# Forget-gate projection packed into one weight tile (high and low halves), and first-pair query/key high parts written by the Scalar engine

A Trainium2 kernel in raw Bass, reviewed for correctness before it was run.

## The reference

~~~python
import jax, jax.numpy as jnp
from jax import lax
import numpy as np
D_MODEL = 1024
BATCH = 1
SEQ = 512
DEPTH = 1
HEAD_DIM = 64
N_HEADS_SB = 8
N_HEADS_FOX = 8
D_SB = N_HEADS_SB * HEAD_DIM
D_FOX = N_HEADS_FOX * HEAD_DIM
D_FF = 2816
CONV_WIDTH = 3
Q_BLOCK = 128
LN_EPS = 1e-5
DEEPNORM_ALPHA = (2.0 * DEPTH) ** 0.25
DEEPNORM_BETA = (8.0 * DEPTH) ** -0.25
FORGET_BIAS_MEAN = 3.0
SPLIT_SIZES = (D_SB, D_SB, D_SB, D_FOX, D_FOX, D_FOX, N_HEADS_FOX, D_MODEL, D_MODEL)
SPLIT_POINTS = tuple(int(v) for v in np.cumsum(SPLIT_SIZES)[:-1])
N_IN = int(sum(SPLIT_SIZES))
kernel_name = 'hybrid_stickbreak_fox_convglu_deepnorm'
def layer_norm(x, g, b):
    xf = x.astype(jnp.float32)
    mean = jnp.mean(xf, axis=-1, keepdims=True)
    var = jnp.mean(jnp.square(xf - mean), axis=-1, keepdims=True)
    y = (xf - mean) * lax.rsqrt(var + LN_EPS)
    return (y * g.astype(jnp.float32) + b.astype(jnp.float32)).astype(x.dtype)
def split_heads(t, n_heads):
    b, s, _ = t.shape
    return t.reshape(b, s, n_heads, HEAD_DIM).transpose(0, 2, 1, 3)
def merge_heads(t):
    b, h, s, d = t.shape
    return t.transpose(0, 2, 1, 3).reshape(b, s, h * d)
def stick_breaking_attention(q, k, v):
    seq = q.shape[2]
    scale = HEAD_DIM ** -0.5
    outs = []
    for i in range(seq // Q_BLOCK):
        end = (i + 1) * Q_BLOCK
        qb = q[:, :, i * Q_BLOCK:end]
        kb, vb = k[:, :, :end], v[:, :, :end]
        z = jnp.einsum('bhqd,bhkd->bhqk', qb, kb).astype(jnp.float32) * scale
        q_pos = jnp.arange(i * Q_BLOCK, end)
        k_pos = jnp.arange(end)
        strict = k_pos[None, :] < q_pos[:, None]
        log_beta = jax.nn.log_sigmoid(z)
        log_one_minus = jnp.where(strict, jax.nn.log_sigmoid(-z), 0.0)
        suffix = lax.cumsum(log_one_minus, axis=3, reverse=True) - log_one_minus
        weights = jnp.where(strict, jnp.exp(log_beta + suffix), 0.0)
        outs.append(jnp.einsum('bhqk,bhkd->bhqd', weights.astype(vb.dtype), vb))
    return jnp.concatenate(outs, axis=2)
def forgetting_attention(q, k, v, cum_log_f):
    seq = q.shape[2]
    scale = HEAD_DIM ** -0.5
    outs = []
    for i in range(seq // Q_BLOCK):
        end = (i + 1) * Q_BLOCK
        qb = q[:, :, i * Q_BLOCK:end]
        kb, vb = k[:, :, :end], v[:, :, :end]
        c_q = cum_log_f[:, :, i * Q_BLOCK:end]
        c_k = cum_log_f[:, :, :end]
        z = jnp.einsum('bhqd,bhkd->bhqk', qb, kb).astype(jnp.float32) * scale
        z = z + c_q[..., :, None] - c_k[..., None, :]
        q_pos = jnp.arange(i * Q_BLOCK, end)
        k_pos = jnp.arange(end)
        causal = k_pos[None, :] <= q_pos[:, None]
        p = jax.nn.softmax(jnp.where(causal, z, -jnp.inf), axis=-1)
        outs.append(jnp.einsum('bhqk,bhkd->bhqd', p.astype(vb.dtype), vb))
    return jnp.concatenate(outs, axis=2)
def causal_depthwise_conv(u, w_conv, b_conv):
    seq = u.shape[1]
    u_pad = jnp.pad(u, ((0, 0), (CONV_WIDTH - 1, 0), (0, 0)))
    y = b_conv
    for tap in range(CONV_WIDTH):
        y = y + w_conv[tap] * u_pad[:, tap:tap + seq]
    return y
def setup_inputs(seed: int = 0) -> dict:
    key = jax.random.key(seed)
    ks = jax.random.split(key, 16)
    f32 = jnp.float32
    x = jax.random.normal(ks[0], (BATCH, SEQ, D_MODEL), f32)
    col_scale = np.ones((N_IN,), np.float32)
    bounds = (0,) + SPLIT_POINTS + (N_IN,)
    for idx in (2, 5):
        col_scale[bounds[idx]:bounds[idx + 1]] = DEEPNORM_BETA
    bias_offset = np.zeros((N_IN,), np.float32)
    bias_offset[bounds[6]:bounds[7]] = FORGET_BIAS_MEAN
    w_in = jax.random.normal(ks[1], (DEPTH, D_MODEL, N_IN), f32) * D_MODEL ** -0.5 * jnp.asarray(col_scale)
    b_in = 0.02 * jax.random.normal(ks[2], (DEPTH, N_IN), f32) + jnp.asarray(bias_offset)
    w_proj_sb = jax.random.normal(ks[3], (DEPTH, D_SB, D_MODEL), f32) * D_SB ** -0.5 * DEEPNORM_BETA
    w_proj_fox = jax.random.normal(ks[4], (DEPTH, D_FOX, D_MODEL), f32) * D_FOX ** -0.5 * DEEPNORM_BETA
    w_out = jax.random.normal(ks[5], (DEPTH, D_MODEL, D_MODEL), f32) * D_MODEL ** -0.5 * DEEPNORM_BETA
    ln1_g = 1.0 + 0.02 * jax.random.normal(ks[6], (DEPTH, D_MODEL), f32)
    ln1_b = 0.02 * jax.random.normal(ks[7], (DEPTH, D_MODEL), f32)
    w_up = jax.random.normal(ks[8], (DEPTH, D_MODEL, 2 * D_FF), f32) * D_MODEL ** -0.5
    w_conv = jax.random.normal(ks[9], (DEPTH, CONV_WIDTH, D_FF), f32) * CONV_WIDTH ** -0.5
    b_conv = 0.02 * jax.random.normal(ks[10], (DEPTH, D_FF), f32)
    w_down = jax.random.normal(ks[11], (DEPTH, D_FF, D_MODEL), f32) * D_FF ** -0.5 * DEEPNORM_BETA
    ln2_g = 1.0 + 0.02 * jax.random.normal(ks[12], (DEPTH, D_MODEL), f32)
    ln2_b = 0.02 * jax.random.normal(ks[13], (DEPTH, D_MODEL), f32)
    return {'x': x, 'w_in': w_in, 'b_in': b_in, 'w_proj_sb': w_proj_sb,
            'w_proj_fox': w_proj_fox, 'w_out': w_out, 'ln1_g': ln1_g, 'ln1_b': ln1_b,
            'w_up': w_up, 'w_conv': w_conv, 'b_conv': b_conv, 'w_down': w_down,
            'ln2_g': ln2_g, 'ln2_b': ln2_b}
def reference(x, w_in, b_in, w_proj_sb, w_proj_fox, w_out, ln1_g, ln1_b,
              w_up, w_conv, b_conv, w_down, ln2_g, ln2_b):
    for l in range(DEPTH):
        h = jnp.einsum('bsd,dn->bsn', x, w_in[l]) + b_in[l]
        q_sb, k_sb, v_sb, q_fx, k_fx, v_fx, f_logit, g_sb, g_fx = jnp.split(h, SPLIT_POINTS, axis=-1)
        o_sb = stick_breaking_attention(split_heads(q_sb, N_HEADS_SB),
                                        split_heads(k_sb, N_HEADS_SB),
                                        split_heads(v_sb, N_HEADS_SB))
        cum_log_f = lax.cumsum(jax.nn.log_sigmoid(f_logit.astype(jnp.float32)), axis=1)
        o_fx = forgetting_attention(split_heads(q_fx, N_HEADS_FOX),
                                    split_heads(k_fx, N_HEADS_FOX),
                                    split_heads(v_fx, N_HEADS_FOX),
                                    cum_log_f.transpose(0, 2, 1))
        y_sb = jnp.einsum('bse,ed->bsd', merge_heads(o_sb), w_proj_sb[l])
        y_fx = jnp.einsum('bse,ed->bsd', merge_heads(o_fx), w_proj_fox[l])
        merged = jax.nn.sigmoid(g_sb) * y_sb + jax.nn.sigmoid(g_fx) * y_fx
        mix = jnp.einsum('bsd,de->bse', merged, w_out[l])
        x = layer_norm(DEEPNORM_ALPHA * x + mix, ln1_g[l], ln1_b[l])
        u = jnp.einsum('bsd,df->bsf', x, w_up[l])
        u_gate, u_val = jnp.split(u, 2, axis=-1)
        a = jax.nn.gelu(causal_depthwise_conv(u_gate, w_conv[l], b_conv[l]), approximate=False) * u_val
        ffn = jnp.einsum('bsf,fd->bsd', a, w_down[l])
        x = layer_norm(DEEPNORM_ALPHA * x + ffn, ln2_g[l], ln2_b[l])
    return x
_drawn_inputs = setup_inputs
def setup_inputs(seed=0):
    import zlib
    import numpy as np
    out = dict(_drawn_inputs(seed))
    spreads = {}
    factors = {'ln1_b': 2.741, 'b_conv': 8.0, 'ln2_g': 2.892, 'ln2_b': 2.747}
    for name, (base, spread) in spreads.items():
        noise = np.random.default_rng([zlib.crc32(name.encode()), seed]).standard_normal(out[name].shape)
        drawn = base * np.exp(spread * noise) if base else spread * noise
        out[name] = __import__('jax').numpy.asarray(drawn.astype(out[name].dtype))
    for name, factor in factors.items():
        out[name] = (out[name] * factor).astype(out[name].dtype)
    return out
~~~

## The kernel before

This version passed the check below.

Parts that the change does not touch are left out, as marked.

~~~python
import concourse.bass as bass
from concourse import mybir
from contextlib import ExitStack
P = 128
D_MODEL = 1024
SEQ = 512
HEAD_DIM = 64
D_SB = 512
D_FOX = 512
N_FORGET = 8
D_FF = 2816
CONV_WIDTH = 3
LN_EPS = 1e-5
ALPHA = 2.0 ** 0.25
KB = D_MODEL // P
SB = SEQ // P
FB = D_FF // P
PAIRS = D_SB // P
HALVES = 2 * PAIRS
NG = 2 * KB
BIG = 1e30
N_F = KB
N_QK0 = N_F + 1
N_PAIR = N_QK0 + 4
# ... lines 25 to 37 left out
FILLS = fills_of_halves()
FIRST = [N_PAIR + sum(map(len, FILLS[:h])) for h in range(HALVES + 1)]
TAIL = HALVES - 1
# ... lines 41 to 54 left out
FILL_BANKS, MIXED_BANKS = banks_of_halves()
QK_BLOCK = {(h // 2 + 1, index): FIRST[h] + k for h in range(HALVES) for k, (kind, index) in enumerate(FILLS[h])
            if kind == "qk"}
N_MERGE = FIRST[HALVES]
N_UP = N_MERGE + KB
N_DOWN = N_UP + 2 * FB
N_BLOCKS = N_DOWN + FB
W_SLOTS = 4
RESIDENT = 5
COL_QK = 0
COL_G = COL_QK + 4 * PAIRS
COL_F = COL_G + NG
COL_CW = COL_F + 1
COL_CB = COL_CW + CONV_WIDTH * FB
COL_SEL = COL_CB + FB
COL_MASK = COL_SEL + 6
N_COLS = COL_MASK + N_FORGET
KEY_OFF = [0, 640, 1024, 512]
QUERY_OFF = [896, 1024, 512, 0]
FLAT = 1280
MASKED = ([(768, 2)], [(384, 1), (1152, 1)])
def layer(nc, xT, x_tok, w_stream, w_out, cols, rows, square, out):
    f32, f32r, bf16 = mybir.dt.float32, mybir.dt.float32r, mybir.dt.bfloat16
    ACT, ALU, AX = mybir.ActivationFunctionType, mybir.AluOpType, mybir.AxisListType
    ds = bass.ds
    K = 1024
# ... lines 81 to 98 left out
    oT_hi = at("oT_hi", [P, KB, SEQ], f32r, area_o)
    oT_lo = at("oT_lo", [P, KB, SEQ], f32r, area_o + 16 * K)
    x1T_hi = at("x1T_hi", [P, KB, SEQ], f32r, area_o)
    x1T_lo = at("x1T_lo", [P, KB, SEQ], f32r, area_o + 16 * K)
    xT_raw = at("xT_raw", [P, KB, SEQ], f32, area_g)
    f_e = at("f_e", [P, SEQ], f32, area_g + 16 * K)
    f_min = at("f_min", [P, SEQ], f32, area_g + 18 * K)
    f_log = at("f_log", [P, SEQ], f32, area_g + 20 * K)
    f_zero = at("f_zero", [P, SEQ], f32, area_g + 22 * K)
    f_cum = at("f_cum", [P, SEQ], f32, area_g)
    f_hi = at("f_hi", [P, SEQ], f32r, area_g + 26 * K)
    f_lo = at("f_lo", [P, SEQ], f32r, area_g + 28 * K)
    f_tmp = at("f_tmp", [P, SEQ], f32, area_g + 30 * K)
    g_all = at("g_all", [P, NG, SEQ], f32, area_g)
    x1 = at("x1", [P, SB, D_MODEL], f32, area_g)
    ln_rows = at("ln_rows", [P, 4, D_MODEL], f32, area_g + 16 * K)
    v_all = at("v_all", [P, SB, 1024], f32, area_a)
    sb_ql = [at("sb_ql0", [P, SEQ], f32r, area_a + 22 * K), at("sb_ql1", [P, SEQ], f32r, area_g + 24 * K)]
    k_lo = at("k_lo", [P, SEQ], f32r, area_a + 24 * K)
    sb_q = [at("sb_q0", [P, SEQ], f32r, area_a + 16 * K), at("sb_q1", [P, SEQ], f32r, area_a + 18 * K)]
    sb_k = [at("sb_k0", [P, SEQ], f32r, area_a + 20 * K), at("sb_k1", [P, SEQ], f32r, area_a + 26 * K)]
    fx_q = [at("fx_q0", [P, SEQ], f32r, area_c + 5952), at("fx_q1", [P, SEQ], f32r, area_g + 28 * K)]
    fx_k = [at("fx_k0", [P, SEQ], f32r, area_c + 5952 + 2 * K), at("fx_k1", [P, SEQ], f32r, area_g + 30 * K)]
    q_bias_rows = at("q_bias_rows", [P, 2, SEQ], f32r, area_a + 66 * K)
    k_bias_rows = at("k_bias_rows", [P, 2, SEQ], f32r, area_a + 28 * K)
# ... lines 124 to 162 left out
    assert COL_MASK + N_FORGET == N_COLS and 4 * N_COLS <= 576
    def plain(ap):
        return ap.bitcast(f32)
    with ExitStack() as ctx:
        ps = ctx.enter_context(nc.psum_tensor("ps", [P, 8 * 512], f32))
        def bank(i):
            return ps[:, 512 * i:512 * (i + 1)]
        SB_PS, FX_PS = 0, 3 * 512
        def sem(name):
            return ctx.enter_context(nc.semaphore(name))
# ... lines 173 to 177 left out
        wout_in = [sem(f"wout_in{k}") for k in range(KB)]
        last_in = [sem(f"last_in{k}") for k in range(RESIDENT)]
        tok_in = [sem(f"tok_in{s}") for s in range(SB)]
        stored = sem("stored")
        first_hi, warm_set = sem("first_hi"), sem("warm_set")
        hi_ready, lo_ready = sem("hi_ready"), sem("lo_ready")
        wout_hi_done, wout_split = sem("wout_hi_done"), sem("wout_split")
        block_done = sem("block_done")
        xhi_ready, xlo_ready = sem("xhi_ready"), sem("xlo_ready")
        const_ready = sem("const_ready")
        v_summed = sem("v_summed")
        v_ready = sem("v_ready")
        f_absed, f_exped, f_lned = sem("f_absed"), sem("f_exped"), sem("f_lned")
        f_mined, f_logged, f_cumed = sem("f_mined"), sem("f_logged"), sem("f_cumed")
        f_split, f_lo_done, f_part, f_ready = sem("f_split"), sem("f_lo_done"), sem("f_part"), sem("f_ready")
        block_read = sem("block_read")
        qk_hi_done, qk_split = sem("qk_hi_done"), sem("qk_split")
        v_hi_done, v_split = sem("v_hi_done"), sem("v_split")
        sel_ready = sem("sel_ready")
        sb_scored, sb_turned, sb_mixed = sem("sb_scored"), sem("sb_turned"), sem("sb_mixed")
        sb_absed, sb_relued, sb_exped, sb_lned = sem("sb_absed"), sem("sb_relued"), sem("sb_exped"), sem("sb_lned")
        sb_summed, sb_logged, sb_weighed = sem("sb_summed"), sem("sb_logged"), sem("sb_weighed")
        sb_w_hi, sb_w_split = sem("sb_w_hi"), sem("sb_w_split")
        fx_scored, fx_turned, fx_mixed = sem("fx_scored"), sem("fx_turned"), sem("fx_mixed")
        fx_maxed, fx_exped, fx_inverted, fx_normed = (sem("fx_maxed"), sem("fx_exped"), sem("fx_inverted"),
# ... lines 203 to 214 left out
        x1_turned, x1_hi_done, x1_split = sem("x1_turned"), sem("x1_hi_done"), sem("x1_split")
        cv_biased, cv_one, cv_done, gelu_done = sem("cv_biased"), sem("cv_one"), sem("cv_done"), sem("gelu_done")
        act_ready, a_hi_done, a_split = sem("act_ready"), sem("a_hi_done"), sem("a_split")
        STACK = 4 * 16
        N_RESIDENT = N_BLOCKS - RESIDENT
        FREE_MERGE = 4
        FREE_ACT = 2
        block = ctx.enter_context(nc.Block())
        def rows_of(e):
            return slice(HEAD_DIM * e, HEAD_DIM * (e + 1))
        def other_rows(e):
            return rows_of(1 - e)
        def v_of_pair(pair, b):
            return v_all[:, :, ds(pair * P + D_SB * b, P)].rearrange("p s (e d) -> p s e d", e=2)
        def a_slot(f):
            return f % W_SLOTS if f < FB - 1 else W_SLOTS
        @block.sync
        def _(sp):
            def load(n, slot):
                sp.dma_start(w_raw[:, slot, :], w_stream[ds(n, 1), :, :].rearrange("o p c -> p (o c)")
                             if not isinstance(n, int) else w_stream[n, :, :]).then_inc(raw_in[slot], 16)
            def load_x(k):
                sp.dma_start(xT_raw[:, k, :], xT[k, :, :]).then_inc(x_in[k], 16)
            sp.dma_start(xT_raw[:, 0, :], xT[0, :, :]).then_inc(x_in[0], 16)
            sp.dma_start(w_raw[:, 0, 0:512], w_stream[0, :, 0:512]).then_inc(first_in, 16)
            sp.dma_start(w_raw[:, 0, 512:1024], w_stream[0, :, 512:1024]).then_inc(raw_in[0], 16)
            for k in range(1, W_SLOTS):
                load_x(k)
                load(k, k)
            for k in range(W_SLOTS, KB):
                load_x(k)
            sp.dma_start(col[:], cols).then_inc(const_in, 16)
            sp.dma_start(ident[:], square[:, 0, :]).then_inc(const_in, 16)
            sp.dma_start(sq_raw[:], square).then_inc(const_in, 16)
# ... lines 249 to 251 left out
            def load_when_free(n):
                sp.wait_ge(block_done, n - (W_SLOTS - 1))
                load(n, n % W_SLOTS)
            def stack(b):
                for e in range(2):
                    own, other = rows_of(e), other_rows(e)
                    q, k = (sb_q[e], sb_k[e]) if b == 0 else (fx_q[e], fx_k[e])
                    k_other = k_lo[own, :] if b == 0 else k_bias_rows[own, e, :]
                    sp.dma_start(plain(q[other, :]), plain(q[own, :])).then_inc(stack_in[b], 16)
                    sp.dma_start(plain(k[other, :]), plain(k_other)).then_inc(stack_in[b], 16)
            for n in range(W_SLOTS, N_PAIR + 3):
                load_when_free(n)
# ... lines 264 to 266 left out
            for h in range(HALVES):
                pair = (h + 1) // 2
                for k in range(len(FILLS[h])):
                    load_when_free(FIRST[h] + 3 + k)
                    if h % 2 == 0 and k == 0:
                        sp.wait_ge(qk_split, pair * 4 + 4)
                        stack(1)
                    if h % 2 == 1 and h < TAIL and k == 2:
                        sp.wait_ge(qk_split, pair * 4 + 2)
                        stack(0)
            load_when_free(N_MERGE + 3)
# ... lines 278 to 292 left out
            with sp.Fori(0, n_loop) as i:
                for j in range(4):
                    sp.wait_ge(block_done, 4 * i + (N_UP + 1 + j))
                    load(4 * i + (N_UP + 4 + j), (N_UP + j) % 4)
            for n in range(N_UP + 4 + 4 * n_loop, N_DOWN + 4):
                load_when_free(n)
            for r in range(2, 4):
                load_row(r)
            sp.wait_ge(block_done, N_DOWN)
            for k in range(RESIDENT):
                sp.dma_start(r_raw[:, k, :], w_stream[N_RESIDENT + k, :, :]).then_inc(last_in[k], 16)
            n_loop = (N_RESIDENT - N_DOWN - 4) // 4
            with sp.Fori(0, n_loop) as i:
                for j in range(4):
                    sp.wait_ge(block_done, 4 * i + (N_DOWN + 1 + j))
                    load(4 * i + (N_DOWN + 4 + j), (N_DOWN + j) % 4)
            for n in range(N_DOWN + 4 + 4 * n_loop, N_RESIDENT):
# ... lines 310 to 317 left out
        def _(pool):
            def low(n, slot):
                pool.wait_ge(hi_ready, n + 1)
                for half_ in range(2):
                    cs = slice(512 * half_, 512 * (half_ + 1))
                    lo = nc.gpsimd.tensor_tensor(w_lo[:, slot, cs], w_raw[:, slot, cs], plain(w_hi[:, slot, cs]),
                                                 ALU.subtract)
                lo.then_inc(lo_ready, 1)
            def v_low(pair):
                for b in range(2):
                    pool.wait_ge(v_hi_done, pair * 2 + (b + 1))
                    nc.gpsimd.tensor_tensor(v_parts[:, b, :, :, 1, :], v_of_pair(pair, b),
                                            plain(v_parts[:, b, :, :, 0, :]), ALU.subtract).then_inc(v_split, 1)
            assert (N_PAIR + 3) % 4 == 0
            pool.wait_ge(first_hi, 1)
            with pool.Fori(0, (N_PAIR + 3) // 4) as i:
                for j in range(4):
                    low(4 * i + j, j)
            pool.wait_ge(v_ready, 2 * SB)
            for h in range(HALVES):
                for n in range(FIRST[h] + 3, FIRST[h + 1] + 3):
                    if n <= N_MERGE:
                        low(n, n % 4)
                    if h % 2 == 0 and n == FIRST[h] + 3:
                        v_low(h // 2)
            low(N_MERGE + 1, (N_MERGE + 1) % 4)
            with pool.Fori(0, 2) as i:
                for j in range(4):
                    d = 4 * i + j
                    low(4 * i + (N_MERGE + 2 + j), (N_MERGE + 2 + j) % 4)
                    pool.wait_ge(wout_hi_done, d + 1)
                    row_block = (slice(None), ds(d, 1))
                    nc.gpsimd.tensor_tensor(wout_lo[row_block].rearrange("p o c -> p (o c)"),
                                            wout_raw[row_block].rearrange("p o c -> p (o c)"),
                                            plain(wout_hi[row_block].rearrange("p o c -> p (o c)")),
                                            ALU.subtract).then_inc(wout_split, 1)
            n_loop = (N_RESIDENT - N_UP - 2) // 4
            with pool.Fori(0, n_loop) as i:
# ... lines 356 to 359 left out
            for k in range(RESIDENT):
                pool.wait_ge(hi_ready, N_RESIDENT + k + 1)
                nc.gpsimd.tensor_tensor(r_lo[:, k, :], r_raw[:, k, :], plain(r_hi[:, k, :]),
                                        ALU.subtract).then_inc(lo_ready, 1)
        @block.scalar
        def _(act):
            def table(index):
                act.add_instruction(mybir.InstLoadActFuncSet(
                    name=nc.get_next_instruction_name(), act_func_set_id=index,
                    engine=mybir.EngineType.Activation))
            def arrived(n, slot, turn):
                act.wait_ge(raw_in[slot], turn * 16 + 16)
            def high(n, slot, turn, used):
                arrived(n, slot, turn)
                if used is not None:
                    act.wait_ge(block_done, used)
                nc.scalar.activation(w_hi[:, slot, :], w_raw[:, slot, :], ACT.Copy).then_inc(hi_ready, 1)
            def high_in_order(n):
                high(n, n % 4, n // 4, n - 3 if n >= 4 else None)
            table(SET_LN_EXP)
            for k in range(KB):
                act.wait_ge(x_in[k], 16)
                nc.scalar.activation(xT_hi[:, k, :], xT_raw[:, k, :], ACT.Copy).then_inc(xhi_ready, 1)
                if k > 0:
                    high_in_order(k)
                    continue
                arrived(0, 0, 0)
                nc.scalar.activation(w_hi[:, 0, 512:1024], w_raw[:, 0, 512:1024], ACT.Copy).then_inc(hi_ready, 1)
            for n in range(N_F, N_F + 3):
                high_in_order(n)
            high_in_order(N_F + 3)
            act.wait_ge(block_done, N_F + 1)
            act.wait_ge(const_in, 48)
            nc.scalar.activation(f_e[:], bank(0), ACT.Abs, bias=col[:, COL_F:COL_F + 1]).then_inc(f_absed, 1)
            act.wait_ge(f_absed, 1)
            nc.scalar.activation(f_e[:], f_e[:], ACT.Exp, scale=-1.0).then_inc(f_exped, 1)
            act.wait_ge(f_exped, 1)
            nc.scalar.activation(f_e[:], f_e[:], ACT.Ln, bias=1.0).then_inc(f_lned, 1)
            def read_qk(pair, j, bank_, done, free):
                act.wait_ge(block_done, done)
                if free is not None:
                    act.wait_ge(qk_split, free)
                bias = (q_bias if j % 2 == 0 else col)[:, ds(pair * 4 + j, 1)]
                nc.scalar.activation(qk_t[:, j % 2, :], bank(bank_), ACT.Identity, bias=bias,
                                     scale=HEAD_DIM ** -0.5 if j % 2 == 0 else 1.0).then_inc(block_read, 1)
            act.wait_ge(const_ready, 1)
            for j in range(4):
                if j < 3:
                    high_in_order(N_QK0 + j + 3)
                read_qk(0, j, 6 + j % 2, N_QK0 + j + 1, j - 1 if j >= 2 else None)
            high_in_order(N_PAIR + 2)
            def read_fill(h, k):
                kind, index = FILLS[h][k]
                if kind == "gate":
                    act.wait_ge(block_done, FIRST[h] + k + 1)
                    nc.scalar.activation(g_all[:, index, :], bank(FILL_BANKS[h][k]), ACT.Identity,
                                         bias=col[:, COL_G + index:COL_G + index + 1]).then_inc(block_read, 1)
                else:
                    pair = h // 2 + 1
# ... lines 419 to 423 left out
            def half(h):
# ... lines 425 to 428 left out
                act.wait_ge(sb_scored, h + 1)
                nc.scalar.activation(sb_t[:], scores, ACT.Abs).then_inc(sb_absed, 1)
                nc.scalar.activation(sb_r[:], scores, ACT.Relu).then_inc(sb_relued, 1)
                act.wait_ge(sb_absed, h + 1)
                nc.scalar.activation(sb_t[:], sb_t[:], ACT.Exp, scale=-1.0).then_inc(sb_exped, 1)
                act.wait_ge(sb_exped, h + 1)
                nc.scalar.activation(sb_t[:], sb_t[:], ACT.Ln, bias=1.0).then_inc(sb_lned, 1)
                if h > 0:
                    act.wait_ge(o_split[1], h)
# ... lines 438 to 449 left out
                if e == 0:
                    if h > 0:
                        act.wait_ge(fx_mixed, h)
                    for b in range(2):
                        nc.scalar.activation(v_parts[:, b, :, :, 0, :], v_of_pair(pair, b),
                                             ACT.Copy).then_inc(v_hi_done, 1)
                act.wait_ge(sb_logged, h + 1)
                nc.scalar.activation(sb_t[:], sb_t[:], ACT.Exp).then_inc(sb_weighed, 1)
                act.wait_ge(fx_turned, h + 1)
                nc.scalar.activation(fx_hi[:], ps[:, FX_PS:FX_PS + FLAT], ACT.Copy).then_inc(fx_w_hi, 1)
                fill(h, 1)
                if len(FILLS[h]) == 4 and h != TAIL:
                    fill(h, 2)
                act.wait_ge(sb_turned, h + 1)
                nc.scalar.activation(sb_hi[:], scores, ACT.Copy).then_inc(sb_w_hi, 1)
                last = 3 if len(FILLS[h]) == 4 and h != TAIL else 2
                read_fill(h, last)
                for b, mixed in ((1, fx_mixed), (0, sb_mixed)):
# ... lines 468 to 471 left out
                    nc.scalar.activation(o_low[b][HEAD_DIM * e:HEAD_DIM * (e + 1), :],
                                         ps[HEAD_DIM:P, place:place + 512], ACT.Copy).then_inc(o_low_done[b], 1)
                high_in_order(FIRST[h] + last + 3)
                if h == TAIL:
# ... lines 476 to 482 left out
            def merged_high(d):
                act.wait_ge(mg_sum, d + 1)
                nc.scalar.activation(mT_hi[:, d, :], bank(MERGE_BANKS[d % 4] + 1), ACT.Copy).then_inc(mg_hi, 1)
            for d in range(KB):
                for b in range(2):
# ... lines 488 to 501 left out
            def x1_high(s):
                for half_ in range(2):
                    act.wait_ge(x1_turned, 2 * s + half_ + 1)
                    nc.scalar.activation(x1T_hi[:, 4 * half_:4 * half_ + 4, P * s:P * (s + 1)],
                                         bank(2 * s + half_).rearrange("p (k c) -> p k c", c=P),
                                         ACT.Copy).then_inc(x1_hi_done, 1)
            for s in range(SB):
                if s > 0:
# ... lines 510 to 513 left out
            def a_high(f, slot):
                act.wait_ge(act_ready, f + (FREE_ACT + 1))
                if not isinstance(f, int) or W_SLOTS <= f < FB - 1:
                    act.wait_ge(block_done, f + (N_DOWN - W_SLOTS + 1))
                nc.scalar.activation(a_hi[:, slot, :], aT[:, ds(f, 1), :].rearrange("p o c -> p (o c)"),
                                     ACT.Copy).then_inc(a_hi_done, 1)
            def up_pair(i):
                for j in range(2):
                    f = 2 * i + j
                    for g in range(2):
                        m = N_UP + 2 * j + g + 3
                        high(None, m % 4, i + m // 4, 4 * i + (m - 3))
                    act.wait_ge(block_done, 4 * i + (N_UP + 2 * j + 1))
                    act.wait_ge(act_ready, f + 1)
                    nc.scalar.activation(conv[:, j, :], bank(2 * j), ACT.Identity,
# ... lines 529 to 549 left out
            for k in range(RESIDENT):
                act.wait_ge(last_in[k], 16)
                nc.scalar.activation(r_hi[:, k, :], r_raw[:, k, :], ACT.Copy).then_inc(hi_ready, 1)
            for f in range(4 + 4 * n_loop, FB):
                a_high(f, a_slot(f))
# ... lines 555 to 557 left out
        def _(dve):
            def split_lo(out_lo, whole, part_hi):
                return nc.vector.tensor_tensor(out_lo, whole, plain(part_hi), ALU.subtract)
            nc.vector.memset(warm[:], 0.0).then_inc(warm_set, 1)
            dve.wait_ge(first_in, 16)
            nc.vector.tensor_copy(w_hi[:, 0, 0:512], w_raw[:, 0, 0:512]).then_inc(first_hi, 1)
            for k in range(KB):
                dve.wait_ge(xhi_ready, k + 1)
                split_lo(xT_lo[:, k, :], xT_raw[:, k, :], xT_hi[:, k, :]).then_inc(xlo_ready, 1)
            dve.wait_ge(const_in, 48)
            nc.vector.tensor_scalar(q_bias[:], col[:, COL_QK:COL_QK + 4 * PAIRS], HEAD_DIM ** -0.5, None,
# ... lines 569 to 573 left out
            for e in range(2):
                nc.vector.memset(plain(sb_ql[e][other_rows(e), :]), 0.0)
            nc.vector.memset(f_zero[:], 0.0).then_inc(const_ready, 1)
            dve.wait_ge(vb_in, 16)
            for i, b in enumerate(V_READ):
                s, br = b // 2, b % 2
                if i < 2 * SB - 1:
                    dve.wait_ge(v_summed, i + 1)
                else:
                    dve.wait_ge(block_done, KB)
                nc.vector.tensor_tensor(v_all[:, s, 512 * br:512 * (br + 1)], bank(b),
                                        vb_row[:, 512 * br:512 * (br + 1)], ALU.add).then_inc(v_ready, 1)
            dve.wait_ge(block_done, N_F + 1)
            dve.wait_ge(f_absed, 1)
            nc.vector.tensor_scalar(f_min[:], bank(0), col[:, COL_F:COL_F + 1], 0.0, ALU.add,
                                    ALU.min).then_inc(f_mined, 1)
            dve.wait_ge(f_mined, 1)
            dve.wait_ge(f_lned, 1)
            nc.vector.tensor_tensor(f_log[:], f_min[:], f_e[:], ALU.subtract).then_inc(f_logged, 1)
            dve.wait_ge(f_logged, 1)
            nc.vector.tensor_tensor_scan(f_cum[:], f_log[:], f_zero[:], 0.0, ALU.add, ALU.add).then_inc(f_cumed, 1)
            dve.wait_ge(f_cumed, 1)
            nc.vector.tensor_copy(f_hi[:], f_cum[:]).then_inc(f_split, 1)
            dve.wait_ge(f_split, 1)
            split_lo(f_lo[:], f_cum[:], f_hi[:]).then_inc(f_lo_done, 1)
            dve.wait_ge(f_lo_done, 1)
            def forget_rows(k, c0, sides):
                nc.vector.tensor_scalar(f_tmp[:], plain(f_lo[:]), col[:, c0 + 1:c0 + 2], col[:, c0 + 2:c0 + 3],
                                        ALU.mult, ALU.add).then_inc(f_part, 1)
                dve.wait_ge(f_part, k + 1)
                for side, r in sides:
                    nc.vector.scalar_tensor_tensor(side, plain(f_hi[r, :]), col[r, c0:c0 + 1], f_tmp[r, :],
                                                   ALU.mult, ALU.add).then_inc(f_ready, 1)
            def select_bias(h, e):
                other = other_rows(e)
                nc.vector.tensor_scalar(q_bias_rows[other, e, :], f_lhs[other, :], col[other, ds(COL_MASK + h, 1)],
                                        None, ALU.mult).then_inc(sel_ready, 1)
            def split_qk(j, m, read):
                dve.wait_ge(block_read, read)
                whole = qk_t[:, j % 2, :]
                halves = [(rows_of(e), e) for e in range(2)]
                hi = [(sb_q, sb_k, fx_q)[j][e][r, :] if j < 3 else k_bias_rows[r, e, :] for r, e in halves]
                for r, e in halves:
                    last = nc.vector.tensor_copy(hi[e], whole[r, :])
                last.then_inc(qk_hi_done, 1)
                dve.wait_ge(qk_hi_done, m + 1)
                for r, e in halves:
                    lo = (sb_ql[e][r, :], k_lo[r, :], q_bias_rows[r, e, :], fx_k[e][r, :])[j]
                    last = split_lo(lo, whole[r, :], hi[e])
                last.then_inc(qk_split, 1)
            split_qk(0, 0, 1)
            forget_rows(0, COL_SEL, [(k_bias_rows[other_rows(e), e, :], other_rows(e)) for e in range(2)])
            split_qk(1, 1, 2)
            dve.wait_ge(f_ready, 2)
            forget_rows(1, COL_SEL + 3, [(f_lhs[:], slice(0, P))])
            dve.wait_ge(f_ready, 3)
            select_bias(0, 0)
            for j in range(2, 4):
# ... lines 632 to 649 left out
            def sb_sums(h, rs=range(SB)):
                dve.wait_ge(sb_relued, h + 1)
                dve.wait_ge(sb_lned, h + 1)
                for r in rs:
                    keys = slice(QUERY_OFF[r], QUERY_OFF[r] + P * (r + 1))
                    nc.vector.tensor_tensor_scan(sb_t[:, keys][:, ::-1], sb_t[:, keys][:, ::-1], sb_r[:, keys][:, ::-1],
                                                 0.0, ALU.add, ALU.add).then_inc(sb_summed, 1)
            def half(h):
                pair, e = h // 2, h % 2
# ... lines 659 to 675 left out
                nc.vector.tensor_tensor(sb_t[:], ps[:, SB_PS:SB_PS + FLAT], sb_t[:],
                                        ALU.subtract).then_inc(sb_logged, 1)
                if h < HALVES - 1:
                    select_bias(h + 1, 1 - e)
                split_next(h, 0)
                dve.wait_ge(fx_w_hi, h + 1)
                split_lo(fx_lo[:], ps[:, FX_PS:FX_PS + FLAT], fx_hi[:]).then_inc(fx_w_split, 1)
                split_next(h, 1)
                split_next(h, 2)
                dve.wait_ge(sb_w_hi, h + 1)
                split_lo(sb_lo[:], ps[:, SB_PS:SB_PS + FLAT], sb_hi[:]).then_inc(sb_w_split, 1)
                split_next(h, 3)
                rows_ = slice(HEAD_DIM * e, HEAD_DIM * (e + 1))
                for b in (1, 0):
# ... lines 690 to 692 left out
                    nc.vector.tensor_tensor(o_sum[b][rows_, :], ps[0:HEAD_DIM, place:place + 512],
                                            o_low[b][rows_, :], ALU.add).then_inc(o_added[b], 1)
                    dve.wait_ge(o_added[b], h + 1)
                    nc.vector.tensor_copy(o_hi, o_sum[b][rows_, :]).then_inc(o_hi_done[b], 1)
# ... lines 697 to 769 left out
            def up_pair(i):
                for j in range(2):
                    f = 2 * i + j
                    for t, (before, after) in ((1, (cv_biased, cv_one)), (2, (cv_one, cv_done))):
                        dve.wait_ge(before, f + 1)
                        nc.vector.scalar_tensor_tensor(
                            conv[:, j, t:SEQ], ps[:, 512 * 2 * j:512 * (2 * j + 1) - t],
                            col[:, ds(f * CONV_WIDTH + (COL_CW + CONV_WIDTH - 1 - t), 1)], conv[:, j, t:SEQ],
                            ALU.mult, ALU.add).then_inc(after, 1)
                    dve.wait_ge(gelu_done, f + 1)
                    dve.wait_ge(block_done, 4 * i + (N_UP + 2 * j + 2))
                    nc.vector.tensor_tensor(aT[:, ds(f, 1), :].rearrange("p o c -> p (o c)"), bank(2 * j + 1),
                                            gelu[:, j, :], ALU.mult).then_inc(act_ready, 1)
# ... lines 783 to 802 left out
        def _(pe):
            def product(out_, lhs, rhs, start=False, stop=False):
                return nc.tensor.matmul(out_, lhs, rhs, start=start, stop=stop, skip_group_check=True)
            def split_product(out_, l_hi, l_lo, r_hi, r_lo, start, stop):
                product(out_, l_hi, r_hi, start=start)
                product(out_, l_hi, r_lo)
                return product(out_, l_lo, r_hi, stop=stop)
            def weight_ready(n):
                pe.wait_ge(lo_ready, n + 1)
            def column_block(n, slot, bank_, ks=range(KB)):
                weight_ready(n)
                for k in ks:
# ... lines 815 to 817 left out
                if KB - 1 in ks:
                    last.then_inc(block_done, 1)
            def v_product(b, k, x_part, w_part, start=False, stop=False):
                s, br = b // 2, b % 2
# ... lines 822 to 826 left out
            for k in range(KB - 1):
                for turn_, (ready_x, x_part, ready_w, w_part) in enumerate((
# ... lines 829 to 835 left out
                    for b in (0, 2, 4, 6, 1, 3, 5, 7):
                        if k == 0 and turn_ == 0 and b == 1:
                            pe.wait_ge(hi_ready, 1)
                        last = v_product(b, k, x_part, w_part, start=k == 0 and turn_ == 0)
                last.then_inc(block_done, 1)
            pe.wait_ge(xlo_ready, KB)
            weight_ready(KB - 1)
            for b in V_READ:
                v_product(b, KB - 1, xT_hi, w_hi)
                v_product(b, KB - 1, xT_lo, w_hi)
                last = v_product(b, KB - 1, xT_hi, w_lo, stop=True)
                last.then_inc(v_summed if b != V_READ[-1] else block_done, 1)
            pe.wait_ge(v_ready, 1)
            column_block(N_F, N_F % 4, 0)
            for j in range(4):
                if j < 2:
                    pe.wait_ge(v_ready, 2 + j)
                else:
                    pe.wait_ge(block_read, j - 1)
                column_block(N_QK0 + j, (N_QK0 + j) % 4, 6 + j % 2)
            def masked(base, places, branch):
                for o, n_blocks in places:
                    mask = mask_bf[:, branch, 0:n_blocks, :].rearrange("p s c -> p (s c)")
                    last = product(ps[:, base + o:base + o + P * n_blocks], ident_bf[:], mask)
                return last
            def half(h):
# ... lines 862 to 864 left out
                def fill(place):
                    at_, end = sum(shares[:place]), sum(shares[:place + 1])
                    while at_ < end:
# ... lines 868 to 870 left out
                        if row == 0 and k < 2:
                            pe.wait_ge(block_read, read_before - 1 + k)
                            if h > 0:
                                pe.wait_ge(o_added[1 - k], h)
                        elif row == 0:
                            pe.wait_ge(block_read, read_before + k - 1)
                        column_block(FIRST[h] + k, (FIRST[h] + k) % 4, bank_, rows_)
                        at_ += len(rows_)
                def turned(base, weights):
                    for r in range(SB):
                        for c in range(r + 1):
                            o = base + KEY_OFF[c] + P * (r - c)
                            last = nc.tensor.transpose(
                                ps[:, o:o + P], weights[:, QUERY_OFF[r] + P * c:QUERY_OFF[r] + P * (c + 1)], ident[:])
                    return last
                fill(0)
                pe.wait_ge(qk_split, pair * 4 + 2)
                if h == 0:
                    pe.wait_ge(v_ready, 2 * SB)
                    pe.wait_ge(f_mined, 1)
                    pe.wait_ge(f_absed, 1)
                else:
                    pe.wait_ge(sb_w_split, h)
                pe.wait_ge(stack_in[0], (pair + 1) * STACK)
                for q, k, first in ((sb_q[e][:], sb_k[e][:], True), (sb_ql[e][:], sb_k[e][:], False)):
                    for r in (3, 2, 1, 0):
                        o, width = SB_PS + QUERY_OFF[r], P * (r + 1)
                        product(ps[:, o:o + width], q[:, P * r:P * (r + 1)], k[:, 0:width], start=first and r > 0)
                    last = masked(SB_PS, MASKED[0 if first else 1], 0)
                last.then_inc(sb_scored, 1)
                fill(1)
                pe.wait_ge(qk_split, pair * 4 + 4)
                if h > 0:
                    pe.wait_ge(fx_w_split, h)
                pe.wait_ge(sel_ready, h + 1)
                pe.wait_ge(stack_in[1], (pair + 1) * STACK)
                for q, k, first in ((q_bias_rows[:, e, :], k_bias_rows[:, e, :], True), (fx_q[e][:], fx_k[e][:], False)):
                    for r in (3, 2, 1, 0):
# ... lines 909 to 918 left out
                fill(4)
                pe.wait_ge(v_split, pair * 2 + 2)
                for b, split, hi, lo, mixed in ((1, fx_w_split, fx_hi, fx_lo, fx_mixed),
                                                (0, sb_w_split, sb_hi, sb_lo, sb_mixed)):
                    place = 512 * MIXED_BANKS[h][b]
                    pe.wait_ge(split, h + 1)
                    pe.wait_ge(block_read, read_before + placed - 1 + (1 - b))
                    for r in range(SB):
                        v = v_parts[:, b, r, e, :, :].rearrange("p t d -> p (t d)")
# ... lines 928 to 936 left out
            with pe.Fori(0, 2) as i:
                for j in range(4):
                    weight_ready(4 * i + (N_MERGE + j))
                    pe.wait_ge(merged, 4 * i + (j + 1))
                    if j == 1:
                        pe.wait_ge(block_read, N_MERGE - N_QK0)
                    for k in (0, 1, 2, 4, 5, 6, 3, 7):
                        if j == 0 and k % PAIRS == PAIRS - 1:
                            pe.wait_ge(o_split[k // PAIRS], HALVES)
                        w = (slice(None), (N_MERGE + j) % 4, slice(P * k, P * (k + 1)))
                        last = split_product(bank(MERGE_BANKS[j] + k // PAIRS), w_hi[w], w_lo[w], oT_hi[:, k, :],
                                             oT_lo[:, k, :], k % PAIRS == 0, k % PAIRS == PAIRS - 1)
                    last.then_inc(block_done, 1)
            def turn(s):
                for half_ in range(2):
# ... lines 952 to 971 left out
            for s in range(1, SB):
                out_part(s, 0, range(KB))
                turn(s - 1)
                out_part(s, 1, range(KB))
            def up(n, slot, bank_, start, end):
                weight_ready(n)
                for k in range(KB):
# ... lines 979 to 1036 left out
V_READ = (0, 6, 7, 1, 2, 3, 4, 5)
MERGE_BANKS = (0, 2, 4, 6)
DOWN_BANKS = ((4, 5), (6, 7), (0, 1), (2, 3))
SET_SIGMOID, SET_LN_EXP, SET_GELU = 2, 6, 10
def kernel(x, w_in, b_in, w_proj_sb, w_proj_fox, w_out, ln1_g, ln1_b, w_up, w_conv, b_conv, w_down, ln2_g, ln2_b):
# ... lines 1042 to 1087 left out
    args = [nc.dram_tensor(name, value.shape, mybir.dt.from_np(value.dtype), kind="ExternalInput").ap()
            for name, value in arrays.items()]
    out = nc.dram_tensor("out_dram", (SEQ, D_MODEL), mybir.dt.float32, kind="ExternalOutput").ap()
# ... lines 1091 to 1094 left out
~~~

## The change

The forget block needs only 64 output columns, so the high weights go into the first half of each 128-column group of `w_hi` and the low weights into the second half. Two products per k-tile then replace three, and the two halves of PSUM are added afterwards through a swapped copy, `f_swap`. For the first head pair, the Scalar engine also writes the rounded high parts of q and k straight from PSUM. The Vector engine then skips its copy and its own wait, and only computes the low parts.

~~~diff
--- before.py
+++ after.py
@@ -107,8 +107,10 @@
     f_zero = at("f_zero", [P, SEQ], f32, area_g + 22 * K)
     f_cum = at("f_cum", [P, SEQ], f32, area_g)
     f_hi = at("f_hi", [P, SEQ], f32r, area_g + 26 * K)
     f_lo = at("f_lo", [P, SEQ], f32r, area_g + 28 * K)
+    f_swap = at("f_swap", [P, SEQ], f32, area_g + 4 * K)
+    f_sum = at("f_sum", [P, SEQ], f32, area_g + 6 * K)
     f_tmp = at("f_tmp", [P, SEQ], f32, area_g + 30 * K)
     g_all = at("g_all", [P, NG, SEQ], f32, area_g)
     x1 = at("x1", [P, SB, D_MODEL], f32, area_g)
     ln_rows = at("ln_rows", [P, 4, D_MODEL], f32, area_g + 16 * K)
@@ -186,8 +188,9 @@
         xhi_ready, xlo_ready = sem("xhi_ready"), sem("xlo_ready")
         const_ready = sem("const_ready")
         v_summed = sem("v_summed")
         v_ready = sem("v_ready")
+        f_swapped, f_summed = sem("f_swapped"), sem("f_summed")
         f_absed, f_exped, f_lned = sem("f_absed"), sem("f_exped"), sem("f_lned")
         f_mined, f_logged, f_cumed = sem("f_mined"), sem("f_logged"), sem("f_cumed")
         f_split, f_lo_done, f_part, f_ready = sem("f_split"), sem("f_lo_done"), sem("f_part"), sem("f_ready")
         block_read = sem("block_read")
@@ -223,8 +226,13 @@
         def rows_of(e):
             return slice(HEAD_DIM * e, HEAD_DIM * (e + 1))
         def other_rows(e):
             return rows_of(1 - e)
+        def high_of(j, e):
+            r = rows_of(e)
+            return (sb_q, sb_k, fx_q)[j][e][r, :] if j < 3 else k_bias_rows[r, e, :]
+        def f_columns(tile, half_):
+            return tile[:, N_F % 4, :].rearrange("p (k c) -> p k c", c=P)[:, :, HEAD_DIM * half_:HEAD_DIM * (half_ + 1)]
         def v_of_pair(pair, b):
             return v_all[:, :, ds(pair * P + D_SB * b, P)].rearrange("p s (e d) -> p s e d", e=2)
         def a_slot(f):
             return f % W_SLOTS if f < FB - 1 else W_SLOTS
@@ -329,11 +337,16 @@
                     nc.gpsimd.tensor_tensor(v_parts[:, b, :, :, 1, :], v_of_pair(pair, b),
                                             plain(v_parts[:, b, :, :, 0, :]), ALU.subtract).then_inc(v_split, 1)
             assert (N_PAIR + 3) % 4 == 0
             pool.wait_ge(first_hi, 1)
-            with pool.Fori(0, (N_PAIR + 3) // 4) as i:
+            with pool.Fori(0, N_F // 4) as i:
                 for j in range(4):
                     low(4 * i + j, j)
+            pool.wait_ge(hi_ready, N_F + 1)
+            nc.gpsimd.tensor_tensor(f_columns(w_hi, 1), f_columns(w_raw, 1), plain(f_columns(w_hi, 0)),
+                                    ALU.subtract).then_inc(lo_ready, 1)
+            for n in range(N_F + 1, N_PAIR + 3):
+                low(n, n % 4)
             pool.wait_ge(v_ready, 2 * SB)
             for h in range(HALVES):
                 for n in range(FIRST[h] + 3, FIRST[h + 1] + 3):
                     if n <= N_MERGE:
@@ -384,25 +397,36 @@
                     high_in_order(k)
                     continue
                 arrived(0, 0, 0)
                 nc.scalar.activation(w_hi[:, 0, 512:1024], w_raw[:, 0, 512:1024], ACT.Copy).then_inc(hi_ready, 1)
-            for n in range(N_F, N_F + 3):
+            arrived(N_F, N_F % 4, N_F // 4)
+            act.wait_ge(block_done, N_F - 3)
+            nc.scalar.activation(f_columns(w_hi, 0), f_columns(w_raw, 0), ACT.Copy).then_inc(hi_ready, 1)
+            for n in range(N_F + 1, N_F + 4):
                 high_in_order(n)
-            high_in_order(N_F + 3)
             act.wait_ge(block_done, N_F + 1)
+            for e in range(2):
+                nc.scalar.activation(f_swap[rows_of(e), :], ps[other_rows(e), 0:SEQ], ACT.Copy).then_inc(f_swapped, 1)
             act.wait_ge(const_in, 48)
-            nc.scalar.activation(f_e[:], bank(0), ACT.Abs, bias=col[:, COL_F:COL_F + 1]).then_inc(f_absed, 1)
+            act.wait_ge(f_summed, 1)
+            nc.scalar.activation(f_e[:], f_sum[:], ACT.Abs, bias=col[:, COL_F:COL_F + 1]).then_inc(f_absed, 1)
             act.wait_ge(f_absed, 1)
             nc.scalar.activation(f_e[:], f_e[:], ACT.Exp, scale=-1.0).then_inc(f_exped, 1)
             act.wait_ge(f_exped, 1)
             nc.scalar.activation(f_e[:], f_e[:], ACT.Ln, bias=1.0).then_inc(f_lned, 1)
             def read_qk(pair, j, bank_, done, free):
                 act.wait_ge(block_done, done)
                 if free is not None:
                     act.wait_ge(qk_split, free)
-                bias = (q_bias if j % 2 == 0 else col)[:, ds(pair * 4 + j, 1)]
-                nc.scalar.activation(qk_t[:, j % 2, :], bank(bank_), ACT.Identity, bias=bias,
-                                     scale=HEAD_DIM ** -0.5 if j % 2 == 0 else 1.0).then_inc(block_read, 1)
+                biases, scale = (q_bias, HEAD_DIM ** -0.5) if j % 2 == 0 else (col, 1.0)
+                read = nc.scalar.activation(qk_t[:, j % 2, :], bank(bank_), ACT.Identity,
+                                            bias=biases[:, ds(pair * 4 + j, 1)], scale=scale)
+                if pair == 0:
+                    for e in range(2):
+                        r = rows_of(e)
+                        read = nc.scalar.activation(high_of(j, e), bank(bank_)[r, :], ACT.Identity,
+                                                    bias=biases[r, ds(j, 1)], scale=scale)
+                read.then_inc(block_read, 1)
             act.wait_ge(const_ready, 1)
             for j in range(4):
                 if j < 3:
                     high_in_order(N_QK0 + j + 3)
@@ -582,11 +606,12 @@
                 else:
                     dve.wait_ge(block_done, KB)
                 nc.vector.tensor_tensor(v_all[:, s, 512 * br:512 * (br + 1)], bank(b),
                                         vb_row[:, 512 * br:512 * (br + 1)], ALU.add).then_inc(v_ready, 1)
-            dve.wait_ge(block_done, N_F + 1)
-            dve.wait_ge(f_absed, 1)
-            nc.vector.tensor_scalar(f_min[:], bank(0), col[:, COL_F:COL_F + 1], 0.0, ALU.add,
+            dve.wait_ge(f_swapped, 2)
+            nc.vector.tensor_tensor(f_sum[:], bank(0), f_swap[:], ALU.add).then_inc(f_summed, 1)
+            dve.wait_ge(f_summed, 1)
+            nc.vector.tensor_scalar(f_min[:], f_sum[:], col[:, COL_F:COL_F + 1], 0.0, ALU.add,
                                     ALU.min).then_inc(f_mined, 1)
             dve.wait_ge(f_mined, 1)
             dve.wait_ge(f_lned, 1)
             nc.vector.tensor_tensor(f_log[:], f_min[:], f_e[:], ALU.subtract).then_inc(f_logged, 1)
@@ -611,13 +636,14 @@
             def split_qk(j, m, read):
                 dve.wait_ge(block_read, read)
                 whole = qk_t[:, j % 2, :]
                 halves = [(rows_of(e), e) for e in range(2)]
-                hi = [(sb_q, sb_k, fx_q)[j][e][r, :] if j < 3 else k_bias_rows[r, e, :] for r, e in halves]
-                for r, e in halves:
-                    last = nc.vector.tensor_copy(hi[e], whole[r, :])
-                last.then_inc(qk_hi_done, 1)
-                dve.wait_ge(qk_hi_done, m + 1)
+                hi = [high_of(j, e) for e in range(2)]
+                if m >= 4:
+                    for r, e in halves:
+                        last = nc.vector.tensor_copy(hi[e], whole[r, :])
+                    last.then_inc(qk_hi_done, 1)
+                    dve.wait_ge(qk_hi_done, m - 3)
                 for r, e in halves:
                     lo = (sb_ql[e][r, :], k_lo[r, :], q_bias_rows[r, e, :], fx_k[e][r, :])[j]
                     last = split_lo(lo, whole[r, :], hi[e])
                 last.then_inc(qk_split, 1)
@@ -845,9 +871,14 @@
                 v_product(b, KB - 1, xT_lo, w_hi)
                 last = v_product(b, KB - 1, xT_hi, w_lo, stop=True)
                 last.then_inc(v_summed if b != V_READ[-1] else block_done, 1)
             pe.wait_ge(v_ready, 1)
-            column_block(N_F, N_F % 4, 0)
+            weight_ready(N_F)
+            for k in range(KB):
+                w = w_hi[:, N_F % 4, P * k:P * (k + 1)]
+                product(bank(0), w, xT_hi[:, k, :], start=k == 0)
+                last = product(bank(0), w, xT_lo[:, k, :], stop=k == KB - 1)
+            last.then_inc(block_done, 1)
             for j in range(4):
                 if j < 2:
                     pe.wait_ge(v_ready, 2 + j)
                 else:
@@ -886,10 +917,9 @@
                 fill(0)
                 pe.wait_ge(qk_split, pair * 4 + 2)
                 if h == 0:
                     pe.wait_ge(v_ready, 2 * SB)
-                    pe.wait_ge(f_mined, 1)
-                    pe.wait_ge(f_absed, 1)
+                    pe.wait_ge(f_summed, 1)
                 else:
                     pe.wait_ge(sb_w_split, h)
                 pe.wait_ge(stack_in[0], (pair + 1) * STACK)
                 for q, k, first in ((sb_q[e][:], sb_k[e][:], True), (sb_ql[e][:], sb_k[e][:], False)):
~~~

## The check

The check is the build for the chip, then a run in the instruction-level simulator with its race detector on. The run must end, and the outputs must be finite and agree with the reference within bounds. The ways it can end:

A. it passes
B. a data race: two accesses to the same memory (SBUF, PSUM or DRAM) that nothing orders, a PSUM bank conflict among them
C. a semaphore race: a wait that different increments can meet, or an increment or clear that is not ordered with a wait and can change what the wait sees
D. deadlock or hang: instructions wait on each other for ever, whether the build finds the cycle, the simulator stops, or the run times out
E. NaN or inf turns up in an output or on the way
F. wrong values: finite, but they differ from the reference by more than the check allows
G. a read of memory that was never written or still holds another tile's data, or an access out of bounds
H. the build refuses the kernel: no space, an operand or instruction that the hardware rules do not allow, or a check of the builder such as low-precision accumulation
I. the chip stops the program with an error

## The review, before the run

**Aliased memory under the new Scalar writes (least trust).** `read_qk` for `pair == 0` now writes `high_of(j, e)` from the Scalar engine. Those tiles used to be written by the Vector engine.
- For j=0, 1 and 3 the targets are `sb_q`, `sb_k` and the own rows of `k_bias_rows`. The forget code writes only `k_bias_rows[other_rows(e), e, :]`, which are different partitions. No visible conflict.
- For j=2, e=1 the target is `fx_q[1][64:128, :]`. `fx_q1` sits at `area_g + 28 * K`, and `f_lo` is `[P, SEQ]` at the same `area_g + 28 * K`. Both are 2 KiB per partition, so they are the same bytes.

`f_lo` is read by both `forget_rows` calls, in `nc.vector.tensor_scalar(f_tmp[:], plain(f_lo[:]), ...)` over all 128 rows. The Vector order is `split_qk(0, 0, 1)`, `forget_rows(0, ...)`, `split_qk(1, 1, 2)`, `forget_rows(1, ...)`, and only then `split_qk(2, ...)`. The old copy into `fx_q` was in that last call, after both reads.

The Scalar waits before its j=2 write are:
- `qk_split` >= 1 (`j - 1 if j >= 2`), which is met after `split_qk(0)`, before either `forget_rows`;
- `block_done` >= 12. The PE reaches it after `block_read` 1, `v_ready` 3 and `lo_ready` 12, none of which covers the forget rows;
- `high_in_order(14)`, which adds `block_done` 11 and a DMA arrival.

No wait implies that `forget_rows(1)`, or even `forget_rows(0)`, has read `f_lo`. The write was safe at `qk_split` 1 when it touched only `qk_t[:, 0, :]`; it is not safe for `fx_q[1]`. In time the Vector engine probably reads first, because block 11 takes 24 matmuls, so values may come out right. Nothing orders the two accesses, however, and a race detector should report Vector read against Scalar write on partitions 64–127.

**Packed weights.** `N_F % 4` is slot 0. Scalar waits for `raw_in[0]` 48 and `block_done` 5. Pool waits for `hi_ready` 9 (eight blocks plus this one). PE waits for `lo_ready` 9. The reload of raw slot 0 (block 12) waits for `block_done` 9, after both readers. Safe.

**Pool loop counts.** Two trips of four cover blocks 0–7, one special block is 8, and `range(9, 16)` is the rest. That is sixteen increments of `lo_ready`, as before. Safe.

**`f_swap`, `f_sum`.** They lie over `xT_raw` k=2 and k=3. `block_done` 9 follows the PE wait for `xlo_ready` KB, so those reads are finished. Later `g_all` writes follow `f_summed` and `qk_split`, and `qk_split` comes after the `f_min` read. Both row halves of `f_swap` are written before the Vector wait for `f_swapped` 2. Safe.

**PSUM bank 0.** Scalar reads both halves, then Vector reads after `f_swapped`, then PE overwrites after `f_summed`. Dropping `f_mined` and `f_absed` is right, since both now read SBUF. `start=k == 0` follows `v_ready` 1. The partition-shifted Scalar copy matches the existing `o_low` form. Safe.

**Semaphores and hang.** `qk_hi_done` now counts from m=4 with wait `m - 3`, so 1 is the first value. `block_read` still rises once per read, on the last of three in-order activations. The Scalar/Vector handshake `f_swapped` → `f_summed` → `f_absed` has no cycle.

**Numerics.** Rows 0–63 hold the high weights times (x_hi + x_lo), and rows 64–127 hold the low weights times the same. Their sum is complete in both halves, provided that the two 64-column halves of the forget block are identical on the host side, which is not shown. Bias and scale in the direct high write match those of `qk_t`.

Chances: A 7%, B 85%, C 1%, D 1%, E 1%, F 2%, G 1%, H 2%, I 0%.

Forecast: B.

## The result

The version failed with a data race.

~~~text
RaceCondition: Single-core race (core 0)
WRITE(fx_q1_88) without proper synchronization with prior op READ(f_lo_72) which is DVE instruction #40, but this WRITE is only synchronized with DVE instructions through #34.
Prior Instruction I-1605 : DVE TensorScalarPtr wait:S[f_ready]>=2 out=[dt.float32@f_tmp_75_set:[[512, 128], [1, 512]]] in=[dt.float32@f_lo_72_set:[[512, 128], [1, 512]], dt.float32@col_117_set+125:[[135, 128], [1, 1]], dt.float32@col_117_set+126:[[135, 128], [1, 1]]] op0=AluOpType.mult reverse0=False op1=AluOpType.add reverse1=False apply_transpose=False is_tensor_scalar_addr=False is_scalar_tensor_tensor=False is_tensor_tensor_scan=False negate_second_output=False  update:S[f_part]++1
Current Instruction I-802 : ACT Activation out=[dt.float32r@fx_q1_88_set+32768:[[512, 64], [1, 512]]] in=[dt.float32@ps_set+265216:[[4096, 64], [1, 512]], dt.float32@q_bias_121_set+1026:[[16, 64], [1, 1]], 0.125, 0] func=ActivationFunctionType.Identity  update:S[block_read]++1
~~~

## The repair

A later version passed the same check. Against the failing version:

~~~diff
--- before.py
+++ after.py
@@ -101,22 +101,22 @@
     x1T_hi = at("x1T_hi", [P, KB, SEQ], f32r, area_o)
     x1T_lo = at("x1T_lo", [P, KB, SEQ], f32r, area_o + 16 * K)
     xT_raw = at("xT_raw", [P, KB, SEQ], f32, area_g)
     f_e = at("f_e", [P, SEQ], f32, area_g + 16 * K)
     f_min = at("f_min", [P, SEQ], f32, area_g + 18 * K)
     f_log = at("f_log", [P, SEQ], f32, area_g + 20 * K)
     f_zero = at("f_zero", [P, SEQ], f32, area_g + 22 * K)
     f_cum = at("f_cum", [P, SEQ], f32, area_g)
     f_hi = at("f_hi", [P, SEQ], f32r, area_g + 26 * K)
-    f_lo = at("f_lo", [P, SEQ], f32r, area_g + 28 * K)
+    f_lo = at("f_lo", [P, SEQ], f32r, area_g + 8 * K)
     f_swap = at("f_swap", [P, SEQ], f32, area_g + 4 * K)
     f_sum = at("f_sum", [P, SEQ], f32, area_g + 6 * K)
-    f_tmp = at("f_tmp", [P, SEQ], f32, area_g + 30 * K)
+    f_tmp = at("f_tmp", [P, SEQ], f32, area_g + 10 * K)
     g_all = at("g_all", [P, NG, SEQ], f32, area_g)
     x1 = at("x1", [P, SB, D_MODEL], f32, area_g)
     ln_rows = at("ln_rows", [P, 4, D_MODEL], f32, area_g + 16 * K)
     v_all = at("v_all", [P, SB, 1024], f32, area_a)
     sb_ql = [at("sb_ql0", [P, SEQ], f32r, area_a + 22 * K), at("sb_ql1", [P, SEQ], f32r, area_g + 24 * K)]
     k_lo = at("k_lo", [P, SEQ], f32r, area_a + 24 * K)
     sb_q = [at("sb_q0", [P, SEQ], f32r, area_a + 16 * K), at("sb_q1", [P, SEQ], f32r, area_a + 18 * K)]
     sb_k = [at("sb_k0", [P, SEQ], f32r, area_a + 20 * K), at("sb_k1", [P, SEQ], f32r, area_a + 26 * K)]
     fx_q = [at("fx_q0", [P, SEQ], f32r, area_c + 5952), at("fx_q1", [P, SEQ], f32r, area_g + 28 * K)]
~~~

## Why

**The fault.** Two declarations share bytes: `f_lo = at("f_lo", [P, SEQ], f32r, area_g + 28 * K)` and `fx_q1` at `area_g + 28 * K`. Both are 2 KiB per partition. Before the change the overlap was harmless. Only the Vector engine wrote the own rows of `fx_q[1]` for pair 0, in `split_qk(2, ...)`, which comes after both `forget_rows` calls in its program and behind that engine's own waits on `f_part` and `f_ready`.

The change moved that write to the Scalar engine: `read = nc.scalar.activation(high_of(j, e), bank(bank_)[r, :], ...)` under `if pair == 0`. The Vector engine's own waits no longer protect `f_lo`.

**Identifying the two instructions.**
- The write is the trip j=2, e=1. Offset 32768 = 64 × 512, so it starts at partition 64. `q_bias` offset 1026 = 64 × 16 + 2, so column 2. PSUM offset 265216 − 64 × 4096 = 3072 = 6 × 512, so bank 6.
- The read is in the second `forget_rows`. `COL_SEL` is 121, so `c0` is 124 and its two pointer scalars are columns 125 and 126, as printed. Its `wait:S[f_ready]>=2` agrees.

**The count.** The only Scalar wait on later Vector progress is `qk_split` at `j - 1` = 1, met by the last `split_lo` of `split_qk(0, 0, 1)`. After it the Vector engine issues:
- three instructions in `forget_rows(0)`;
- two in `split_qk(1)`, which no longer copies because m < 4;
- the `f_tmp` instruction of `forget_rows(1)`.

That is six, and 34 + 6 = 40, the tool's two numbers. The wait on `block_done` 12 adds nothing, because the PE and Pool waits behind it reach no later Vector instruction. The first `forget_rows` read of `f_lo`, by the same count #35, is also uncovered; the tool names only the later one.

**The repair.** `f_lo` moves to `area_g + 8 * K`. The early write into `fx_q[1]` then touches no byte of `f_lo`, so the hazard itself is gone. This is a cure, not a silenced check, and no wait had to be added.

The new place lies over `xT_raw` k=4. Its readers are finished: the Vector engine's own `split_lo` comes earlier and is covered by that engine's later wait on `f_summed`, and that `split_lo` waited for the Scalar copy through `xhi_ready`.

Moving `f_tmp` to `area_g + 10 * K` does not bear on the reported pair. Its old place is that of `fx_k1`, but for pair 0 the Scalar engine writes `k_bias_rows` at j=3, not `fx_k`. The low part in `fx_k` is still written by the Vector engine, after its last use of `f_tmp`. The move takes the same kind of overlap away, but nothing printed needs it.

**Not settled.** Moving `f_lo` alone was not run, nor was an added wait on `f_ready` 3 before the j=2 write. The order of the later `g_all` writes over the new places depends partly on lines left out; that the repaired version passed is the evidence. The run stopped at this pair, so it does not show the failing version's numerical results.

## On a chip

It could do harm: the engines run independently, and the Trainium skill's "Trainium Architecture — The Big Picture" calls unsynchronised concurrent access to the same memory a real hazard. If the Scalar write landed first, `forget_rows` would take query values for `f_lo` on partitions 64–127, which would give wrong forget biases wherever the selecting columns of `col`, not printed here, are not zero; the code shows no error that would report it. The tool lists the read as the prior operation, so in the simulated order it came first; whether a chip would ever reverse the two is not shown.

## The review in hindsight

The forecast was right, and it named the pair the tool printed. The deciding step was to check every target of `high_of(j, e)` against the `at(...)` offsets, then to ask what the Scalar engine waits for: "`qk_split` >= 1 (`j - 1 if j >= 2`), which is met after `split_qk(0)`, before either `forget_rows`". The tool's "through #34" is exactly that point. Following `block_done` 12 back through the PE and Pool waits closed another route by which an order could have existed.

The review did not note that `f_tmp` lies under `fx_k1`. For this version that made no difference, since the Scalar engine does not write `fx_k` here.

## What to carry to other kernels

When a write moves from one engine to another, list every other tensor that overlaps the same bytes: the old engine's own waits may have been the only thing that kept them apart. Then re-read each wait in front of the moved write. A semaphore value that was enough for the old target, here `qk_split` 1 for `qk_t`, may come too early for the new one. Giving the short-lived tensor bytes that are already dead can cure such a race without a wait, but the new place has to be checked in the same way: its earlier readers and writers, and whatever is written there later.
